# A change to a kernel

A Trainium2 kernel in raw Bass. Each change is traced through the code before it is run; then its result is given, and at the end why.

## The inputs

From the reference program:

~~~python
D_MODEL = 1024
BATCH = 1
SEQ = 256
DEPTH = 1
GLA_HEADS = 4
GLA_DK = D_MODEL // 2 // GLA_HEADS
GLA_DV = D_MODEL // GLA_HEADS
GLA_QK_W = GLA_HEADS * GLA_DK
GLA_V_W = GLA_HEADS * GLA_DV
GLA_GATE_RANK = 16
GLA_GATE_NORMALIZER = 16.0
GLA_LOG_GATE_MIN = -0.5
GLA_CHUNK = 64
SWA_HEADS = 8
SWA_KV_HEADS = 2
SWA_HEAD_DIM = 128
SWA_Q_W = SWA_HEADS * SWA_HEAD_DIM
SWA_KV_W = SWA_KV_HEADS * SWA_HEAD_DIM
SWA_WINDOW = 128
SWA_BLOCK = 128
ROPE_THETA = 10000.0
D_FF = -(-8 * D_MODEL // (3 * 256)) * 256
NORM_EPS = 1e-6
IN_SPLITS = (GLA_QK_W, GLA_QK_W, GLA_V_W, GLA_V_W, GLA_GATE_RANK, GLA_GATE_RANK,
             SWA_Q_W, SWA_KV_W, SWA_KV_W, D_MODEL, D_MODEL)
D_IN = sum(IN_SPLITS)
DEPTH_2 = 2
MLA_HEADS = 4
QK_NOPE = 128
QK_ROPE = 64
V_HEAD = 128
Q_RANK = 384
KV_RANK = 256
Q_BLOCK = 128
HG_HEADS = 4
HG_KEY = 128
HG_VAL = 128
HG_CHUNK = 64
MLA_WIDTH = MLA_HEADS * V_HEAD
HG_WIDTH = HG_HEADS * HG_VAL
HG_FDIM = HG_HEADS * HG_KEY
DENSE_FF = 2816
TOP_K = 2
def setup_inputs(seed=0):
    out = dict(first_inputs(seed))
    for name, value in second_inputs(seed + 1).items():
        if name != "x":
            out[name + "_2"] = value
    return out
def setup_inputs(seed=0):
    import zlib
    import numpy as np
    out = dict(_drawn_inputs(seed))
    spreads = {}
    factors = {'gla_gate_bias_fwd': 4.422,
     'gla_gate_bias_bwd': 2.817,
     'gla_out_norm_g': 3.125,
     'swa_q_norm_g': 3.329,
     'swa_k_norm_g': 4.454,
     'swa_sinks': 8.0,
     'q_a_norm_2': 5.192,
     'kv_a_norm_2': 4.609,
     'hg_lower_bounds_2': 8.0,
     'hg_out_norm_2': 4.821,
     'ffn_norm_2': 3.601}
    for name, (base, spread) in spreads.items():
        noise = np.random.default_rng([zlib.crc32(name.encode()), seed]).standard_normal(out[name].shape)
        drawn = base * np.exp(spread * noise) if base else spread * noise
        out[name] = __import__('jax').numpy.asarray(drawn.astype(out[name].dtype))
    for name, factor in factors.items():
        out[name] = (out[name] * factor).astype(out[name].dtype)
    return out
~~~

## The kernel

This version passes the check below. Parts that the changes do not touch are left out, as marked.

~~~python
from contextlib import ExitStack
import math
import numpy as np
import concourse.bass as bass
from concourse import mybir
from concourse.bass import IndirectOffsetOnAxis
ALU = mybir.AluOpType
ACT = mybir.ActivationFunctionType
F32 = mybir.dt.float32
F32R = mybir.dt.float32r
I32 = mybir.dt.int32
U32 = mybir.dt.uint32
# ... lines 13 to 84 left out
def gemm_plan():
# ... lines 86 to 107 left out
    add("FFN", "f1", 0, 0)
    for layer in range(2):
# ... lines 110 to 115 left out
        add(f"c1_{layer}", w, 512, base - 512)
        add(f"hi_{layer}", w, base + 1024, 512)
        for i in range(2):
            add(f"qb{i}_{layer}", f"w_q_b_2_{layer}", 384 * i, 384, Q_RANK // P)
        for i in range(2):
            add(f"kvb{i}_{layer}", f"w_kv_b_2_{layer}", 512 * i, 512, KV_RANK // P)
        add(f"wo_{layer}", f"w_out_2_{layer}", 0, D)
        if layer == 0:
            add("FFN", "f2", 0, 0)
    return plan
def pair_plan():
    plan = [("gT", 1), ("hT_f0", 4), ("z", 4), ("gb", 4), ("tail", 2), ("gkT", 2), ("gqT", 2), ("sT", 5),
            ("gsc", 4), ("ssc0", 4), ("gst", 4), ("ssc1", 4), ("go", 4), ("sP0", 4), ("sP1", 4), ("so", 4),
            ("soT", 4), ("goT", 4), ("mT", 4), ("hT_f1", 4), ("row_f1", 1)]
    for layer in range(2):
        level = [(f"hlev{n}_{layer}", T) for n in range(len(LEVELS) + 1)]
        plan += [(f"hT_l{layer}", 4), (f"hb_{layer}", 2), (f"hkT_{layer}", 2), (f"ht_{layer}", 1),
                 (f"hqT_{layer}", 2), *level[0:4], (f"cT_{layer}", 3), *level[4:6], (f"hst_{layer}", 1),
                 (f"mpT_{layer}", 3), level[6], (f"msc0_{layer}", 2),
                 level[7], (f"msc1_{layer}", 2), (f"ho_{layer}", 2), (f"mP_{layer}", 3), (f"mo_{layer}", 2),
                 (f"mixT_{layer}", 4),
                 (f"hT_g{layer}", 4)]
        if layer == 0:
            plan += [("row_g0", 1)]
    plan += [("router", 1), ("ranks", 1), ("counts", 1)]
    return plan
def build(nc, A, out):
    gemm_at, jobs = {}, 0
    for name, _, _, width, _ in gemm_plan():
        if name in ("FFN", "lr"):
            continue
        halves = [name.replace("wo", f"wo{i}") for i in range(2)] if width == D else [name]
        for part in halves:
            gemm_at[part], jobs = jobs, jobs + T
    pair_at, pair_end, n = {}, {}, 0
    for name, banks in pair_plan():
        pair_at[name], pair_end[name] = n, n + banks
        n += banks
    loads, subs, span = [], [], {}
    def stream(name, src, k_tiles, width, cuts):
        for n, piece in enumerate(cuts):
            subs.append((len(loads), n == 0, piece))
        loads.append((src, k_tiles, width))
        span[name] = (span.get(name, (len(subs) - len(cuts), 0))[0], len(subs))
    ffn_range = {}
    for name, weight, start, width, k in gemm_plan():
        if name != "FFN":
            src = A[weight].rearrange("(k p) n -> p k n", p=P)[:, :, start:start + width]
            if k < KD:
                stream(name, src, k, width, [None])
            elif width == D:
                for k0 in (0, 4):
                    for i in range(2):
                        stream(f"{name}.{i}.{k0}", src[:, k0:k0 + 4, 512 * i:512 * (i + 1)], 4, 512,
                               [("k", 0, 2), ("k", 2, 2)])
            elif width == 512:
                for k0 in (0, 4):
                    if name == "sq0" and k0 == 0:
                        for k1 in (0, 2):
                            stream(name, src[:, k1:k1 + 2, :], 2, width, [("k", 0, 2)])
                        continue
                    stream(name, src[:, k0:k0 + 4, :], 4, width, [("k", 0, 2), ("k", 2, 2)])
            else:
                n = KD if KD * width <= SUB else KD // 2
                stream(name, src, KD, width, [("k", k0, n) for k0 in range(0, KD, n)])
            continue
        ffn_range[weight] = [len(subs), 0]
        down = A[f"{weight}_down"].rearrange("(k p) n -> p k n", p=P)
        for u in range(FFN_UNITS + 1):
            if u < FFN_UNITS:
                for kind in ("gate", "up"):
                    src = A[f"{weight}_{kind}"].rearrange("(k p) n -> p k n", p=P)
                    stream(f"{weight}_{kind}{u}", src[:, :, u * FF_UNIT:(u + 1) * FF_UNIT], KD, FF_UNIT,
                           [("n", j * P, P) for j in range(2)])
            if u >= 1:
                stream(f"{weight}_down{u - 1}", down[:, 2 * (u - 1):2 * u, :], 2, D, [("k", 0, 1), ("k", 1, 1)])
        ffn_range[weight][1] = len(subs)
    for suffix in ("", "_0", "_1"):
        for i in range(2):
            span[f"wo{i}{suffix}"] = (span[f"wo{suffix}.{i}.0"][0], span[f"wo{suffix}.{i}.4"][1])
# ... lines 196 to 202 stand in the diff
        maker = "w_lo_by_vector" if by_vector else "w_lo_by_gpsimd"
        if piece is not None:
            made["w_hi_ready"] += 1
            made[maker] += 1
        hi_count.append(made["w_hi_ready"])
        lo_count.append((maker, made[maker]))
    USED0, HI0, LO0 = len(subs), made["w_hi_ready"], made["w_lo_by_vector"]
    load_freed = {}
    for j, (i, _, piece) in enumerate(subs):
        load_freed[i] = lo_count[j] if piece is not None else ("w_used", j + 1)
    with ExitStack() as ctx:
        sems = {}
        def sem(name):
            if name not in sems:
                sems[name] = ctx.enter_context(nc.semaphore(name))
            return sems[name]
        def sb(name, words, dtype=F32):
            return ctx.enter_context(nc.sbuf_tensor(name, [P, words], dtype))
        arena = sb("arena", DENSE_SLOTS * SLOT + SCRATCH + WORK)
        x_sb = sb("x_sb", T * D)
        h_sb = sb("h_sb", T * D)
        left_sb = sb("left_sb", 2 * KD * TOKENS, F32R)
        w_hi_sb, w_lo_sb = (sb(f"w_{n}_sb", BUFFERS * SUB, F32R) for n in ("hi", "lo"))
        hid_hi_sb, hid_lo_sb = (sb(f"hid_{n}_sb", 2 * 512, F32R) for n in ("hi", "lo"))
        const_sb = sb("const_sb", CONST_WORDS)
        level_masks = ctx.enter_context(nc.sbuf_tensor("level_masks", [P, (len(LEVELS) + 1) * P], I32))
        small = sb("small_sb", 240)
        more = sb("more_sb", KD * EXPERTS + 256 + 256)
        bank = [ctx.enter_context(nc.psum_tensor(f"bank{i}", [P, 512], F32)) for i in range(8)]
        gemm_bank, pair_bank = bank[0:4], bank[4:8]
        def room(at, words):
            assert at + words <= SCRATCH + WORK
            at += DENSE_SLOTS * SLOT
            return arena[:, at:at + words]
        def work(at, words):
            assert at + words <= WORK
            at += DENSE_SLOTS * SLOT + SCRATCH
            return arena[:, at:at + words]
        def scratch(at, words):
            assert at + words <= SCRATCH
            return arena[:, DENSE_SLOTS * SLOT + at:DENSE_SLOTS * SLOT + at + words]
        def slot(i, k, n):
            return arena[:, i * SLOT:i * SLOT + k * n].rearrange("p (k n) -> p k n", k=k)
        def piece_of(view, piece):
            axis, start, size = piece
            return view[:, start:start + size, :] if axis == "k" else view[:, :, start:start + size]
        def sum_bank(tag, half, t):
            return pair_bank[(pair_at[f"hT_l{('f1', 'f2').index(tag)}"] + 2 * half + t) % 4]
        def raw(j):
            i, _, piece = subs[j]
            return piece_of(slot(slot_of[i], *loads[i][1:]), piece)
        def buffer(store, j, k, n):
            at = (j % BUFFERS) * SUB
            return store[:, at:at + k * n].rearrange("p (k n) -> p k n", k=k)
        small_used = [0]
        def tiny(words):
            at = small_used[0]
            small_used[0] += words
            assert small_used[0] <= 240
            return small[:, at:at + words]
        def const(name, *shape):
            at, w = CONST_AT[name]
            return const_sb[:, at:at + w]
        def tiles(ap, t=T):
            return ap.rearrange("p (t n) -> p t n", t=t)
        def over(ap, position, size):
            ap = ap.unsqueeze(position)
            shape = list(ap.shape)
            shape[position] = size
            return ap.to_broadcast(shape)
        le, ge, gt, lt, ident, ones = (const(c) for c in ("le", "ge", "gt", "lt", "ident", "ones"))
        window, causal = tiles(const("window")), tiles(const("causal"))
        swa_cos, swa_sin = tiles(const("swa_cos")), tiles(const("swa_sin"))
        lb_at = CONST_AT["window"][0]
        bounds = tiles(const_sb[:, lb_at:lb_at + 1024])
        bound_rest, bound_low = bounds[:, 0, :], bounds[:, 1, :]
        iota, inv_freq = const("iota"), const("inv_freq")
        x, h = tiles(x_sb[:, :]), tiles(h_sb[:, :])
        left_both = left_sb[:, :].rearrange("p (s k n) -> p s k n", s=2, k=KD)
        left_hi, left_lo = left_both[:, 0, :, :], left_both[:, 1, :, :]
# ... lines 283 to 288 left out
        norms = ("f0", "f1", "l0", "g0", "l1", "g1")
# ... lines 290 to 356 left out
        x_ready = {"f1": "x_mixed_f", "g0": "x_mixed_0", "g1": "x_mixed_1", "l0": "x_ffn_0", "l1": "x_ffn_1"}
        def wide(u):
            return 2 <= u < FFN_UNITS - 1
        def added_ahead(tag):
            return (FFN_UNITS - 3) * (tag == "f2")
        def ffn_bank(tag, u, kind, i=0):
            at = 2 * kind + i if wide(u) else 2 * (u % 2) + kind
            return gemm_bank[(gemm_at[{"f1": "wo0", "f2": "wo0_0"}[tag]] + at) % 4]
# ... lines 365 to 428 left out
                sp.wait_ge(sem("w_lo_by_vector"), it * MOE_SUBS + (LO0 + 2 * i + 2))
# ... lines 430 to 491 left out
        def _(pool):
# ... lines 493 to 507 left out
            column(gain_T["f1"], A["norm_ffn_g"][0])
# ... lines 509 to 521 left out
                    pool.wait_ge(sem("w_hi_ready"), hi_count[j])
                    pool.tensor_tensor(buffer(w_lo_sb, j, k, n), w, buffer(w_hi_sb, j, k, n).bitcast(F32),
                                       ALU.subtract).then_inc(sem("w_lo_by_gpsimd"), 1)
# ... lines 525 to 580 left out
        def _(pe):
# ... lines 582 to 590 left out
                    pe.wait_ge(sem("w_hi_ready"), hi_count[j])
# ... lines 592 to 833 left out
            out_gemm("wo", "mT", {(0, 1): {0: lambda: turn_merged(range(2, 4))},
                                  (4, 1): {0: lambda: turn_x("f1", range(0, 2))}})
# ... lines 836 to 874 left out
                    pe.wait_ge(sem("w_hi_ready"), hi_count[j])
# ... lines 876 to 916 left out
            ffn("f1", "f1", lambda banks: turn_x("l0", banks))
            for l in range(2):
# ... lines 919 to 1043 left out
                if l == 0:
                    ffn("f2", "g0", lambda banks: turn_x("l1", banks))
# ... lines 1046 to 1094 left out
                    pe.wait_ge(sem("w_lo_by_vector"), it * MOE_SUBS + (LO0 + j + 1))
# ... lines 1096 to 1191 left out
        def _(act):
# ... lines 1193 to 1210 left out
            def mixed(gemms, ready, tag):
                split_to(span[gemms[0]][1] + BUFFERS)
                if tag != "f1":
# ... lines 1214 to 1235 left out
                        .then_inc(sem("w_hi_ready"), 1)
# ... lines 1237 to 1250 left out
                        act.activation(buffer(w_hi_sb, j, *w.shape[1:]), w, ACT.Copy).then_inc(sem("w_hi_ready"), 1)
# ... lines 1252 to 1366 left out
            mixed(("wo0", "wo1"), "x_mixed_f", "f1")
            def ffn(tag):
                for u in range(FFN_UNITS):
                    gate_end = span[f"{tag}_gate{u}"][1]
                    split_to(gate_end + BUFFERS)
                    act.wait_ge(sem("f_scaled"), FFN_UNITS * (tag == "f2") + u + 1)
# ... lines 1373 to 1376 left out
                    if 1 <= u <= EXPERTS:
                        fill_rows(EXPERTS * (tag == "f2") + u - 1)
                split_to(ffn_range[tag][1] + BUFFERS)
# ... lines 1380 to 1390 left out
            ffn("f1")
# ... lines 1392 to 1395 left out
            for l in range(2):
# ... lines 1397 to 1480 left out
                if l == 0:
                    ffn("f2")
# ... lines 1483 to 1580 left out
        def _(dve):
# ... lines 1582 to 1605 left out
            def split_out(name, gain=None, banks=range(KD // 2), pieces=0, freed=None):
                if freed is not None:
                    dve.wait_ge(sem("w_used"), freed)
                for i in banks:
# ... lines 1610 to 1627 left out
                    if pieces:
                        lo_to(low[0] + pieces)
            def expert_lo(it, pieces):
                for j in pieces:
                    dve.wait_ge(sem("w_hi_ready"), it * MOE_SUBS + (HI0 + j + 1))
                    dve.tensor_tensor(expert_buffer(w_lo_sb, j), expert_piece(j % MOE_SUBS),
                                      expert_buffer(w_hi_sb, j).bitcast(F32), ALU.subtract) \
                        .then_inc(sem("w_lo_by_vector"), 1)
            low = [0]
            def lo_to(end):
                for j in range(low[0], end):
                    if subs[j][2] is not None and lo_count[j][0] == "w_lo_by_vector":
                        w = raw(j)
                        dve.wait_ge(sem("w_hi_ready"), hi_count[j])
                        dve.tensor_tensor(buffer(w_lo_sb, j, *w.shape[1:]), w,
                                          buffer(w_hi_sb, j, *w.shape[1:]).bitcast(F32), ALU.subtract) \
                            .then_inc(sem("w_lo_by_vector"), 1)
                    low[0] = j + 1
# ... lines 1646 to 1656 left out
            last_out = {"f1": "wo1", "g0": "wo1_0", "g1": "wo1_1"}
# ... lines 1658 to 1667 left out
            for i in range(1, KD // 2):
# ... lines 1669 to 1675 left out
                lo_to(i + 1)
            lo_to(8)
# ... lines 1678 to 1681 left out
            lo_to(FIRST_SUBS)
# ... lines 1683 to 1878 left out
            def ffn(tag, norm_tag, done, next_tag):
                for u in range(FFN_UNITS):
                    if tag == "f2" and u == 3:
# ... lines 1882 to 1884 left out
                    lo_to(min(gate_end + BUFFERS, ffn_range[tag][1]))
                    if u == 0:
                        copy_out(f"row_{norm_tag}", 0, f_row, P, TOKENS)
                    def add_halves(to, kind, name):
                        for i in range(2):
                            both = ffn_bank(tag, u, kind, i)[:, :].rearrange("p (s n) -> p n s", s=2)
                            ins = dve.tensor_reduce(tiles(to)[:, i, :], both, AX_X, ALU.add)
                        ins.then_inc(sem(name), 1)
                        dve.wait_ge(sem(name), added_ahead(tag) + u - 1)
                    dve.wait_ge(sem("w_used"), gate_end)
                    gate = tiles(ffn_bank(tag, u, 0)[:, :])
                    if wide(u):
                        gate = tiles(f_gate[u % 2])
                        add_halves(f_gate[u % 2], 0, "gate_added")
                    mul(tiles(f_gate[u % 2]), gate, row, "f_scaled")
                    lo_to(min(up_end + BUFFERS, ffn_range[tag][1]))
                    dve.wait_ge(sem("w_used"), up_end)
                    up = tiles(ffn_bank(tag, u, 1)[:, :])
                    if wide(u):
                        up = tiles(f_up)
                        add_halves(f_up, 1, "up_added")
                    mul(tiles(f_up), up, row)
                    dve.wait_ge(sem(f"{tag}_silu"), u + 1)
                    mul(f_hid, f_silu[u % 2], f_up)
                    link(dve.tensor_copy(hid_hi[u % 2], f_hid))
                    dve.tensor_tensor(hid_lo[u % 2], f_hid, hid_hi[u % 2].bitcast(F32), ALU.subtract) \
                        .then_inc(sem(f"{tag}_hid"), 1)
                    dve.wait_ge(sem(f"{tag}_hid"), told(f"{tag}_hid"))
                lo_to(ffn_range[tag][1] + AFTER_FFN)
                dve.wait_ge(sem("half_done"), ("f1", "f2").index(tag) + 1)
                for half in range(2):
                    if half == 1:
                        dve.wait_ge(sem("w_used"), ffn_range[tag][1])
                    for t in range(T):
                        part = x[:, t, half * 512:(half + 1) * 512]
                        dve.tensor_tensor(part, part, sum_bank(tag, half, t)[:, :], ALU.add).then_inc(sem(done), 1)
                        dve.wait_ge(sem(done), told(done))
                    split_out(f"hT_{next_tag}", gain_T[next_tag], range(2 * half, 2 * half + 2),
                              freed=span[f"{tag}_up{FFN_UNITS - 1}"][1])
            residual("", "x_mixed_f", "f1")
            norm("f1")
            ang, turns, rest = (tiles(scratch(64 * i, 64)) for i in range(3))
            link(dve.tensor_copy(pos_f, position))
            for t in range(T):
                link(dve.tensor_scalar(ang[:, t, :], inv_freq, pos_f[:, t:t + 1], None, ALU.mult))
            magic = float(1.5 * 2 ** 23)
            link(dve.tensor_scalar(turns, ang, 1.0 / TWO_PI, None, ALU.mult))
            link(dve.tensor_scalar(turns, turns, magic, None, ALU.add))
            link(dve.tensor_scalar(turns, turns, magic, None, ALU.subtract))
            part1 = 6.28125
            part2 = float(np.float32(round((TWO_PI - part1) * 2 ** 20) / 2 ** 20))
            for n, part in enumerate((part1, part2, TWO_PI - part1 - part2)):
                link(dve.scalar_tensor_tensor(rest, turns, -part, ang if n == 0 else rest, ALU.mult, ALU.add))
            edge = 3.1415925
            dve.tensor_scalar(rope_sin[:, :, 32:64], rest, edge, -edge, ALU.min, ALU.max) \
                .then_inc(sem("angle_ready"), 1)
            dve.wait_ge(sem("angle_ready"), told("angle_ready"))
            link(dve.tensor_scalar(rest, rest, np.pi / 2, None, ALU.add))
            link(dve.tensor_scalar(turns, rest, edge, -TWO_PI, ALU.is_gt, ALU.mult))
            link(dve.tensor_tensor(rest, rest, turns, ALU.add))
            dve.tensor_scalar(rope_cos[:, :, 0:32], rest, edge, -edge, ALU.min, ALU.max) \
                .then_inc(sem("angle_ready"), 1)
            dve.wait_ge(sem("angle_ready"), told("angle_ready"))
            ffn("f1", "f1", "x_ffn_0", "l0")
            dve.wait_ge(sem("sines"), 1)
            link(dve.tensor_copy(rope_cos[:, :, 32:64], rope_cos[:, :, 0:32]))
            negate(rope_sin[:, :, 0:32], rope_sin[:, :, 32:64])
            for l in range(2):
                mean_square(f"l{l}")
                factor(f"l{l}")
                if l == 1:
                    lo_to(ffn_range["f2"][1] + 5)
                if l == 0:
                    dve.wait_ge(sem("bounds_landed"), 32)
                    link(dve.tensor_tensor(bound_sum, bound_rest, bound_low, ALU.max))
                    dve.tensor_tensor(bounds, bounds, over(bound_sum, 1, 2), ALU.subtract) \
                        .then_inc(sem("bounds_shifted"), 1)
                dve.wait_ge(sem("w_used"), span[f"hf_{l}"][1])
                for t in range(T):
                    dve.tensor_scalar(n_z[:, t, :], gemm_bank[(gemm_at[f"hf_{l}"] + t) % 4][:, :], rinv[:, t:t + 1],
                                      LEAST_LOGIT, ALU.mult, ALU.max).then_inc(sem("gemm_read"), 1)
# ... lines 1966 to 1972 stand in the diff
                    dve.scalar_tensor_tensor(n_lf, n_z, 0.0, soft, ALU.min, ALU.subtract).then_inc(sem("n_lf_ready_0"), 1)
                    dve.scalar_tensor_tensor(n_k, n_z, 0.0, soft, ALU.max, ALU.add).then_inc(sem("n_k_ready"), 1)
                else:
                    odds, share = tiles(n_tmp[0]), tiles(n_tmp[2])
                    dve.wait_ge(sem("z_odds"), 2)
                    link(dve.scalar_tensor_tensor(share, n_z, 0.0, odds, ALU.is_ge, ALU.max))
                    mul(share, share, over(bound_rest, 1, T))
# ... lines 1980 to 1991 stand in the diff
                    part = slice(t * 512, (t + 1) * 512)
                    dve.wait_ge(sem("k_turned"), T * l + t + 1)
                    dve.tensor_tensor(n_kb[:, part], n_bT[:, part], bank_of(f"hkT_{l}", t)[:, :], ALU.add) \
                        .then_inc(sem("pair_read"), 1)
                    dve.wait_ge(sem("pair_read"), told("pair_read"))
                dve.tensor_tensor(n_kt, bank_of(f"ht_{l}", 0)[:, :], n_k[:, 0, :], ALU.subtract).then_inc(sem("pair_read"), 1)
                dve.wait_ge(sem("pair_read"), told("pair_read"))
                def blocks(a, half):
                    return a.rearrange("p (n c) -> p n c", c=2 * half)
                def halves(a, half):
                    return a.rearrange("p (n s c) -> p n s c", s=2, c=half)
                def level_diff(n):
                    half = LEVELS[n - 1]
                    if n >= 3:
                        dve.wait_ge(sem(f"level_exp_{l}"), 2 * (n - 2))
                    middle = over(blocks(n_bT, half)[:, :, half - 1], 2, half)
                    for side, source in enumerate((n_kb, n_bT)):
                        dve.tensor_tensor(halves(n_E[n % 2], half)[:, :, side, :], halves(source, half)[:, :, side, :],
                                          middle, ALU.subtract).then_inc(sem(f"level_diff_{l}"), 1)
                def level_scale(n):
                    half = LEVELS[n - 1]
                    dve.wait_ge(sem(f"level_exp_{l}"), 2 * n)
                    part = halves(n_X[n % 2], half)[:, :, 1, :]
                    mul(part, part, halves(n_qT, half)[:, :, 1, :], f"level_ready_{l}")
                def level_take(n):
                    for t in range(T):
                        b = tiles(bank_of(f"hlev{n}_{l}", t)[:, :], 4)
                        to = tiles(n_at[:, t * 512:(t + 1) * 512], 4)
                        if n == 0:
                            mul(to, b, over(ident, 1, 4), "pair_read")
                        else:
                            mask = over(level_masks[:, n * P:(n + 1) * P], 1, 4)
                            dve.copy_predicated(to, mask, b).then_inc(sem("pair_read"), 1)
                            dve.wait_ge(sem("pair_read"), told("pair_read"))
                def rotate(part, heads):
                    ra, rb = work(1280, 256), work(1536, 256)
                    for t in range(T):
                        a_, b_ = (r[:, 0:heads * ROPE].rearrange("p (h d) -> p h d", h=heads) for r in (ra, rb))
                        mul(a_, part(t), over(rope_cos[:, t, :], 1, heads))
                        mul(b_[:, :, 0:32], part(t)[:, :, 32:64], over(rope_sin[:, t, 0:32], 1, heads))
                        mul(b_[:, :, 32:64], part(t)[:, :, 0:32], over(rope_sin[:, t, 32:64], 1, heads))
                        dve.tensor_tensor(part(t), a_, b_, ALU.add).then_inc(sem(f"m_rot_{l}"), 1)
                        dve.wait_ge(sem(f"m_rot_{l}"), told(f"m_rot_{l}"))
                def normalize_c():
                    dve.wait_ge(sem(f"c_ss_{l}"), 2 * T)
                    mean(head_ms[:, 8:10], head_ms[:, 8:10], Q_RANK, "vector_step")
                    mean(head_ms[:, 10:12], head_ms[:, 10:12], KV_RANK, "c_ms")
                    dve.wait_ge(sem("c_rinv"), l + 1)
                    for n, (lo, hi) in enumerate(((0, Q_RANK), (Q_RANK, Q_RANK + KV_RANK))):
                        for t in range(T):
                            at = 8 + 2 * n + t
                            dve.tensor_scalar(n_c[:, t, lo:hi], n_c[:, t, lo:hi], head_rinv[:, at:at + 1], None,
                                              ALU.mult).then_inc(sem(f"c_normed_{l}"), 1)
                            dve.wait_ge(sem(f"c_normed_{l}"), told(f"c_normed_{l}"))
                def gate_hgrn():
                    dve.wait_ge(sem(f"head_root_{l}"), 1)
                    link(dve.reciprocal(head_rinv[:, 0:8], head_rinv[:, 0:8]))
                    for t in range(T):
                        o = n_o[:, t, :].rearrange("p (g d) -> p g d", d=P)
                        mul(o, o, over(head_rinv[:, 4 * t:4 * t + 4], 2, P))
                    for t in range(T):
                        mul(n_o[:, t, :], n_o[:, t, :], n_g[:, t, :], f"hg_mixed_{l}")
                level_diff(1)
                for t in range(T):
                    copy_out(f"hqT_{l}", t, n_qT[:, t * 512:(t + 1) * 512])
                level_diff(2)
                level_take(0)
                level_scale(1)
                dve.wait_ge(sem("n_qd_exp"), l + 1)
                mul(n_qd, n_qd, n_qT[:, 512:1024], "n_qd_ready")
                level_diff(3)
                level_scale(2)
                level_take(1)
                level_diff(4)
                level_scale(3)
                level_take(2)
                normalize_c()
                rotate(lambda t: n_c[:, t, Q_RANK + KV_RANK:].rearrange("p (h d) -> p h d", h=1), 1)
                level_take(3)
                for i in range(3):
# ... lines 2072 to 2114 left out
                if l == 0:
                    norm("g0")
                    ffn("f2", "g0", "x_ffn_1", "l1")
# ... lines 2118 to 2290 left out
~~~

## The check

Each version is built for the chip and then run in the instruction-level simulator with its race detector on. The run must end, and the outputs must be finite and agree with the reference within bounds. A version can fail by a data race, a semaphore race, a deadlock, NaN or inf, wrong values, a read of memory that it has not written, or a refusal by the build. The simulator fills memory that was never written with NaN and refuses most reads of bytes that still belong to an earlier tile.

## Change 1, to the kernel above

~~~diff
--- before.py
+++ after.py
@@ -196,7 +196,7 @@
     slot_of = [i % DENSE_SLOTS for i in range(len(loads))]
     landed = [16 * (i // DENSE_SLOTS + 1) for i in range(len(loads))]
     FIRST_SUBS = span["sq1"][0] + 2
-    AFTER_FFN, GATE_PIECES = 2, {"f1": 2, "f2": 8}
+    AFTER_FFN, GATE_PIECES = 2, {"f1": 2, "f2": 10}
     hi_count, lo_count, made = [], [], {"w_hi_ready": 0, "w_lo_by_vector": 0, "w_lo_by_gpsimd": 0}
     for j, (_, _, piece) in enumerate(subs):
         by_vector = j < FIRST_SUBS or any(lo + BUFFERS <= j < hi + GATE_PIECES.get(tag, AFTER_FFN) for tag, (lo, hi) in ffn_range.items())
@@ -1966,7 +1966,7 @@
                 dve.wait_ge(sem("gemm_read"), gemm_at[f"hf_{l}"] + T)
                 absolute(tiles(n_tmp[0]), n_z, "z_abs")
                 if l == 1:
-                    lo_to(ffn_range["f2"][1] + 7)
+                    lo_to(ffn_range["f2"][1] + 8)
                 soft = tiles(n_tmp[1])
                 if l == 0:
                     dve.wait_ge(sem("z_soft"), 1)
@@ -1980,12 +1980,13 @@
                     dve.wait_ge(sem("z_soft"), 2)
                     link(dve.scalar_tensor_tensor(odds, odds, 1.0, over(bound_low, 1, T), ALU.add, ALU.mult))
                     dve.tensor_tensor(odds, odds, share, ALU.add).then_inc(sem("f_ready"), 1)
-                    lo_to(ffn_range["f2"][1] + 8)
+                    lo_to(ffn_range["f2"][1] + 9)
                     link(dve.scalar_tensor_tensor(n_k, n_z, 0.0, soft, ALU.max, ALU.add))
                     dve.wait_ge(sem("f_log"), 1)
                     dve.tensor_tensor(n_lf, odds, soft, ALU.subtract).then_inc(sem("n_lf_ready_1"), 1)
                     dve.wait_ge(sem("rest_log"), 1)
                     dve.tensor_tensor(n_k, n_k, over(log_rest, 1, T), ALU.subtract).then_inc(sem("n_k_ready"), 1)
+                    lo_to(ffn_range["f2"][1] + 10)
                 for t in range(T):
                     copy_out(f"hb_{l}", t, n_bT[:, t * 512:(t + 1) * 512])
                 for t in range(T):
~~~

### Trace

1. The hunks:
   - `GATE_PIECES["f2"]` goes from 8 to 10. This moves `by_vector`, `lo_count`, `LO0` and `load_freed`, hence the values of `w_lo_by_vector` and `w_lo_by_gpsimd`.
   - After `z_abs` in layer 1, `lo_to(hi+7)` becomes `lo_to(hi+8)`, where hi is `ffn_range["f2"][1]`.
   - After `f_ready`, `lo_to(hi+8)` becomes `lo_to(hi+9)`.
   - After the `n_k_ready` increment, `lo_to(hi+10)` is new.
   - Memory touched: `w_lo_sb`, `w_hi_sb` and arena slots. No tile is added.

2. Which pieces change hands? `lo + BUFFERS <= j < hi + 10` now includes hi+8 and hi+9. Both lie past `FIRST_SUBS`, so GpSimd made them before. The Pool test that skips vector pieces is left out. The printed DVE side tests `lo_count[j][0] == "w_lo_by_vector"`, from the same list.

3. Does DVE emit every vector piece exactly once? Printed calls give hi+2 (`AFTER_FFN`), hi+5, hi+8, hi+9, hi+10. With `low[0]` rising, they emit hi, hi+1; hi+2..hi+4; hi+5..hi+7; hi+8; hi+9. The count 10 equals the new constant. Stopping at hi+8 would have left two increments missing, but the calls to hi+9 and hi+10 cover them. All stand under `l == 1`; the middle one is in the `else` of `if l == 0`, as is the last. Single emission closes.

4. Do later waits follow the count? `LO0 = made["w_lo_by_vector"]` rises by two, and DVE makes two more increments. The expert waits, `it * MOE_SUBS + (LO0 + j + 1)` on PE and `LO0 + 2 * i + 2` on SP, shift alike. `HI0` is unchanged, since ACT still makes every hi piece. Only the maker label differs. Closed.

5. Can a slot be reloaded early, one load being split between two makers? `load_freed[i]` keeps the last piece's maker and count only. A 512-wide load of four k tiles is `("k",0,2),("k",2,2)`, two pieces. `hf_1` gives two such loads, hi..hi+3. Whatever follows, `c1` or another 512 load, also comes in pairs until the q_b pieces, so the boundary at hi+10 falls between loads, as hi+8 did. No mixed load is seen, though the names on lines 110 to 115 are left out.

6. Is the lo buffer safe to write? The DVE write waits `dve.wait_ge(sem("w_hi_ready"), hi_count[j])`. The hi write goes to the same ring index j % BUFFERS. ACT's wait before that write is left out, but the Pool write waited on the same printed count, so the guard moves with the piece. The operands are SBUF tensors in a `tensor_tensor` subtract that DVE already runs in this form. `w_lo_sb` is F32R as before.

7. Same-engine neighbours: the new subtract writes `w_lo_sb`, which the `n_k` subtract and `copy_out` do not touch. `told` counts for `pair_read` or `vector_step` are not raised. The Trainium skill's Vector engine page says a same-engine read-after-write needs a semaphore; no later DVE line reads these bytes here.

8. Does a cycle appear at hi+7, now emitted before the `z_soft` wait? It needs ACT to have split hi+7. ACT's FFN tail has `split_to(ffn_range[tag][1] + BUFFERS)`, so pieces through hi+BUFFERS-1 are split before layer 1. DVE has already waited `w_used` of `span["hf_1"][1]` = hi+4, so buffers through hi+3+BUFFERS are free. `z_abs` is already signalled, so ACT can proceed. The value of BUFFERS and ACT's layer lines are left out. Nothing printed puts ACT's split of hi+7 behind a later DVE event.

9. Does hi+9, behind the `f_log` and `rest_log` waits, close a cycle? PE cannot use hi+9 until DVE passes `rest_log`. A deadlock through these waits needs ACT to require PE's use of hi+9, or a product of it, before `rest_log` or `f_log`. ACT's `f_log` follows `f_ready`, which DVE signals before either late piece. hi+8 is emitted before the `f_log` wait. `hf_1` uses hi..hi+3 and the next four pieces end at hi+7, emitted early; so the gemm holding hi+8 and hi+9 comes later. The hb turn that DVE next waits for in `copy_out` comes after hi+9 is emitted, so PE needing hi+9 before hb is served. The deciding ACT lines 1397 to 1480 are left out.

10. Weighing: counts, makers, slots and buffers agree. The riskiest new access is piece hi+9 behind `rest_log`; `lo_to(ffn_range["f2"][1] + 10)` standing ahead of `copy_out(f"hb_{l}", ...)` closes the printed part. A deadlock through ACT's unseen split order is the remaining possibility. The forecast is a pass.

Verdict before the run: it passes the check (chance of passing: 71 in 100).

### Result

The version passed the check.

## Why change 1 passed

A near version failed with a data race:

~~~text
RaceCondition: Single-core race (core 0)
WRITE(arena) without proper synchronization with prior op READ(arena) which is DVE instruction #697, but this WRITE is only synchronized with DVE instructions through #692. The current op is SDMA packets on HWDGE queue of SP (qSPDynamicHW) engines 0,1,2,3,4,5,6,7,8,9,10,11,12,13,14,15 (#135 on engine 0).
Prior Instruction I-15578 : DVE TensorTensor wait:S[w_hi_ready]>=248 out=[dt.float32r@w_lo_sb_set+3072:[[4096, 128], [1, 1024]]] in=[dt.float32@arena_set+2048:[[30336, 128], [1, 1024]], dt.float32@w_hi_sb_set+3072:[[4096, 128], [1, 1024]]] op=AluOpType.subtract  update:S[w_lo_by_vector]++1
[cut]
~~~

From that version to this one:

~~~diff
--- before.py
+++ after.py
@@ -197,5 +197,5 @@
     landed = [16 * (i // DENSE_SLOTS + 1) for i in range(len(loads))]
     FIRST_SUBS = span["sq1"][0] + 2
-    AFTER_FFN, GATE_PIECES = 2, {"f1": 2, "f2": 9}
+    AFTER_FFN, GATE_PIECES = 2, {"f1": 2, "f2": 10}
     hi_count, lo_count, made = [], [], {"w_hi_ready": 0, "w_lo_by_vector": 0, "w_lo_by_gpsimd": 0}
     for j, (_, _, piece) in enumerate(subs):
@@ -1987,4 +1987,5 @@
                     dve.wait_ge(sem("rest_log"), 1)
                     dve.tensor_tensor(n_k, n_k, over(log_rest, 1, T), ALU.subtract).then_inc(sem("n_k_ready"), 1)
+                    lo_to(ffn_range["f2"][1] + 10)
                 for t in range(T):
                     copy_out(f"hb_{l}", t, n_bT[:, t * 512:(t + 1) * 512])
~~~

The change could most easily have broken at the arena reload. The assignment `load_freed[i] = lo_count[j] if piece is not None else ("w_used", j + 1)` runs for every piece, so a load keeps only its last piece's maker and count. A load split between makers would let its slot be reloaded after GpSimd's subtract alone, while DVE still reads the first piece.

The near version had `"f2": 9`: hi+8 went to DVE and hi+9 to GpSimd (hi is `ffn_range["f2"][1]`). Its message names that kind of pair: an SP write to the arena against DVE #697, a `w_lo_by_vector` subtract reading `arena_set+2048`, with DVE ordered only through #692. That #697 is piece hi+8 is likely, since the message gives no piece index.

With 10, both pieces belong to DVE, so the retained count is hi+9's `w_lo_by_vector` count, which hi+8 also had to feed. `lo_to(ffn_range["f2"][1] + 10)` makes that increment. The rule comes from the code and message; the Trainium skill's architecture page agrees that engines synchronise only through semaphores. That no later load is split rests on left-out plan lines and on the pass.

The trace in hindsight. The forecast was right. Step 5 decided it: `load_freed[i]` "keeps the last piece's maker and count only", and a boundary at hi+10 falls between two-piece loads. Step 10 nevertheless ranked the ACT order in step 9 as the main risk.

Step 3 is false in "All stand under `l == 1`": the hi+2 call is in `ffn`, run for f2 under `if l == 0`. Its count still recounts to 2+3+3+1+1 = 10.

Step 5 rests on left-out lines for the order of loads and for `c1`'s width; steps 8 and 9 rest on left-out ACT lines and `BUFFERS`. The pass settles those doubts for the simulator: no deadlock, and no race reported. A chip run is not run.

To carry over. When the split of pieces between two engines moves, check that no load straddles the boundary if its release keeps only the last piece's semaphore, and that the engine taking the pieces emits all of them.
